# A change to a kernel

A Trainium2 kernel in Tile. Each change is traced through the code before it is run; then its result is given, and at the end why.

## The inputs

From the reference program:

~~~python
D_MODEL = 1024
BATCH = 1
SEQ = 256
DEPTH = 2
RWKV_HEADS = 8
RWKV_HEAD_DIM = 64
RWKV_WIDTH = RWKV_HEADS * RWKV_HEAD_DIM
DECAY_LORA = 64
ICLR_LORA = 64
VRES_LORA = 32
GATE_LORA = 128
RWKV_GN_EPS = 64e-5
MLA_HEADS = 8
QK_NOPE_DIM = 64
QK_ROPE_DIM = 32
MLA_QK_DIM = QK_NOPE_DIM + QK_ROPE_DIM
MLA_V_DIM = 64
MLA_WIDTH = MLA_HEADS * MLA_V_DIM
Q_LORA_RANK = 256
KV_LORA_RANK = 128
ROPE_THETA = 10000.0
Q_BLOCK = 128
GDN_HEADS = 8
GDN_K_DIM = 64
GDN_V_DIM = 64
GDN_WIDTH = GDN_HEADS * GDN_V_DIM
GDN_QKV = 2 * GDN_HEADS * GDN_K_DIM + GDN_HEADS * GDN_V_DIM
GDN_CONV = 4
GDN_CHUNK = 64
N_BRANCH = 3
FF_DENSE = 2816
N_EXPERTS = 8
TOP_K = 2
FF_EXPERT = 3584
MOE_BLOCK = 128
PLE_DIM = 256
NORM_EPS = 1e-6
RWKV_IN_SIZES = (RWKV_WIDTH, RWKV_WIDTH, RWKV_WIDTH, DECAY_LORA, ICLR_LORA, GATE_LORA)
MLA_IN_SIZES = (Q_LORA_RANK, KV_LORA_RANK, QK_ROPE_DIM)
GDN_IN_SIZES = (GDN_QKV, GDN_HEADS, GDN_HEADS, GDN_WIDTH)
RWKV_IN = sum(RWKV_IN_SIZES)
~~~

The reference program's inputs, by name, type and shape:

~~~text
x: float32 [1, 256, 1024]
p: float32 [2, 1, 256, 256]
positions: int32 [1, 256]
norm_mix_g: float32 [2, 1024]
w_in: float32 [2, 1024, 7344]
rwkv_mu: float32 [2, 1792]
rwkv_w0: float32 [2, 512]
rwkv_w_up: float32 [2, 64, 512]
rwkv_a0: float32 [2, 512]
rwkv_a_up: float32 [2, 64, 512]
rwkv_g_up: float32 [2, 128, 512]
rwkv_k_k: float32 [2, 512]
rwkv_k_a: float32 [2, 512]
rwkv_r_k: float32 [2, 8, 64]
rwkv_ln_g: float32 [2, 512]
rwkv_ln_b: float32 [2, 512]
vres_mu: float32 [1, 1024]
vres_down: float32 [1, 1024, 32]
vres_up: float32 [1, 32, 512]
vres_b: float32 [1, 512]
mla_q_norm_g: float32 [2, 256]
mla_kv_norm_g: float32 [2, 128]
mla_w_uq: float32 [2, 256, 768]
mla_w_ukv: float32 [2, 128, 1024]
mla_qk_norm_q: float32 [2, 96]
mla_qk_norm_k: float32 [2, 96]
gdn_conv_w: float32 [2, 4, 1536]
gdn_a_log: float32 [2, 8]
gdn_dt_bias: float32 [2, 8]
gdn_norm_g: float32 [2, 64]
w_br_rwkv: float32 [2, 512, 1024]
w_br_mla: float32 [2, 512, 1024]
w_br_gdn: float32 [2, 512, 1024]
w_out: float32 [2, 1024, 1024]
norm_ffn_g: float32 [2, 1024]
ffn_wg: float32 [1, 1024, 2816]
ffn_wu: float32 [1, 1024, 2816]
ffn_wd: float32 [1, 2816, 1024]
moe_router: float32 [1, 1024, 8]
moe_wg: float32 [1, 8, 1024, 3584]
moe_wu: float32 [1, 8, 1024, 3584]
moe_wd: float32 [1, 8, 3584, 1024]
ple_proj: float32 [2, 256, 1024]
ple_gate: float32 [2, 1024, 1024]
ple_norm_g: float32 [2, 1024]
~~~

## The kernel

This version passes the check below. Parts that the changes do not touch are left out, as marked.

~~~python
import math
from itertools import chain, cycle
from contextlib import ExitStack
import numpy as np
import concourse.bass as bass
import concourse.tile as tile
from concourse import mybir
F32 = mybir.dt.float32
F32R = mybir.dt.float32r
I32 = mybir.dt.int32
AF = mybir.ActivationFunctionType
OP = mybir.AluOpType
# ... lines 13 to 15 left out
D = 1024
# ... lines 17 to 28 left out
    _VC[_name] = (_n, _w)
    _n += _w
NV = _n
NZC = 29
# ... lines 33 to 44 stand in the diff
def weave(main, *fills, by=8):
    due = [0.0] * len(fills)
    for n, _ in enumerate(main):
        for i, (g, r) in enumerate(fills):
            due[i] += r[min(n // by, len(r) - 1)]
            while due[i] >= 1.0:
                next(g, None)
                due[i] -= 1.0
class Build:
    def __init__(self, tc, A, out, dbg=None, stop=None):
        self.tc, self.nc, self.A, self.out = tc, tc.nc, A, out
# ... lines 56 to 60 left out
    def chunk(self, src, buf=None):
        if buf and buf[2]:
            pool, tag, bufs = buf
            raw = pool.tile([128, 2048], F32, name="rawm", tag=tag, bufs=bufs)
            self.nc.sync.dma_start(raw, src)
            return [raw[:, 0:1024], raw[:, 1024:2048]]
        res = []
        for i in range(2):
            raw = self.rawp.tile([128, 1024], F32, name="raw", tag="raw")
            self.nc.sync.dma_start(raw, src[:, i * 1024:(i + 1) * 1024])
            res.append(raw)
        return res
    def split(self, raw):
        nc = self.nc
        h, l = (next(self.leads).tile([128, 1024], F32R, name=n, tag="H") for n in ("wh", "wl"))
        nc.scalar.copy(h, raw)
        nc.vector.tensor_sub(l, raw, h.bitcast(F32))
        return h, l
    def mm3(self, ps, wh, wl, xh, xl, first, last):
        nc = self.nc
        nc.tensor.matmul(ps, wh, xh, start=first, stop=False)
        nc.tensor.matmul(ps, wh, xl, start=False, stop=False)
        nc.tensor.matmul(ps, wl, xh, start=False, stop=last)
# ... lines 84 to 94 left out
    def rstd(self, out, ss, scale, eps):
        nc = self.nc
        shp = list(ss.shape)
        x = self.sm.tile(shp, F32, name="rs_x", tag="rs_x")
        t = self.sm.tile(shp, F32, name="rs_t", tag="rs_t")
        nc.vector.tensor_scalar(x, ss, scale, eps, op0=OP.mult, op1=OP.add)
        nc.scalar.activation(t, x, AF.Ln)
        nc.scalar.activation(out, t, AF.Exp, scale=-0.5)
        yield
        nc.vector.tensor_mul(t, out, out)
        nc.vector.tensor_mul(t, t, x)
        nc.vector.tensor_scalar(t, t, -0.5, 1.5, op0=OP.mult, op1=OP.add)
        nc.vector.tensor_mul(out, out, t)
    def warm(self, n, ps):
        for _ in range(n):
            self.nc.tensor.matmul(ps[:, 0:128], self.ones, self.ones, start=True, stop=True)
    def turn(self, src, tiles, tt, i, put=lambda x: x):
        for k in range(4 * i, 4 * i + 4):
            put(self.nc.tensor.transpose(tiles[2 * tt + i][:, k % 4], src[:, tt, k * 128:(k + 1) * 128], self.ident))
    def turned(self, tiles, uh, ul, put=lambda x: x):
        nc = self.nc
        for i in range(2):
            for tt in range(2):
                w = (slice(None), slice(4 * i, 4 * i + 4), slice(tt * 128, (tt + 1) * 128))
                after = put(nc.scalar.copy(uh[w], tiles[2 * tt + i]))
                put(nc.vector.tensor_sub(ul[w], tiles[2 * tt + i], uh[w].bitcast(F32)))
        return after
    def normalise(self, tt, out, gains):
        nc, seq = self.nc, self.seq
        while self.squares and self.squares[0][0] <= tt:
            self.square()
        ss, x, t, rs = (self.ss[:, tt, i:i + 1] for i in range(2, 6))
        seq(nc.scalar.activation(rs, ss, AF.Ln, scale=1.0 / D, bias=1e-6))
        last = seq(nc.scalar.activation(rs, rs, AF.Exp, scale=-0.5))
        if tt:
            yield
        seq(nc.vector.scalar_tensor_tensor(t, rs, x, rs, op0=OP.mult, op1=OP.mult))
        seq(nc.vector.scalar_tensor_tensor(rs, t, 1.5, rs, op0=OP.add, op1=OP.mult))
        for i in range(2):
            w = slice(i * 512, i * 512 + 512)
            self.normed = last, seq(nc.vector.scalar_tensor_tensor(out[:, tt, w], self.h[:, tt, w], rs, gains[:, w],
                                                                   op0=OP.mult, op1=OP.mult))
            yield
    def normalise_both(self, out, gains):
        steps = [self.normalise(tt, out, gains) for tt in range(2)]
        for tt in (0, 1, 0, 1, 1):
            next(steps[tt])
    def norm_split(self, hn, gains, uh, ul, tiles):
        with self.tc.high_priority():
            self.normalise_both(hn, gains)
            for tt in range(2):
                for i in range(2):
                    self.turn(hn, tiles, tt, i)
            return self.turned(tiles, uh, ul, self.seq)
    def mm_passes(self, outs, ws, uh, ul):
        for x, part, first, last in ((uh, 0, True, False), (ul, 0, False, False), (uh, 1, False, True)):
            for ps, w in zip(outs, ws):
                for k in range(8):
                    self.nc.tensor.matmul(ps, w[part][:, k * 128:(k + 1) * 128], x[:, k], start=first and k == 0,
# ... lines 154 to 160 left out
    def in_order(self, block, first):
        last = {}
        for i in block.instructions[first:]:
# ... lines 164 to 168 left out
    def behind(self, ins):
        st = ExitStack()
        for i in ins:
            st.enter_context(self.tc.issue_after(i.ins))
        return st
    def changed(self, tt, hf, junk):
        if (tt, hf) == (0, 0):
            self.ss = self.sm.tile([128, 2, 6], F32, name="ss", tag="ss", bufs=1)
        self.squares.append((tt, hf, junk))
    def square(self):
        nc, seq = self.nc, self.seq
        tt, hf, junk = self.squares.pop(0)
        seq(nc.scalar.activation(junk, self.h[:, tt, hf * 512:(hf + 1) * 512], AF.Square,
                                 accum_out=self.ss[:, tt, hf:hf + 1]))
        if hf:
            ss, x = self.ss[:, tt, 2:3], self.ss[:, tt, 3:4]
            seq(nc.vector.tensor_add(ss, self.ss[:, tt, 0:1], self.ss[:, tt, 1:2]))
            seq(nc.vector.tensor_scalar(x, ss, -0.5 / D, -0.5e-6, op0=OP.mult, op1=OP.add))
    def rows_mm(self, n, src, x, done, ahead=()):
# ... lines 188 to 190 left out
        for k in range(n):
            xh, xl = x(k)
            if k % 2 == 0:
                raw = ahead[k // 2] if k // 2 < len(ahead) else self.chunk(src(k // 2))
            wh, wl = self.split(raw[k % 2])
            if k >= n - 2:
                last.append((k, xh, xl, wh, wl))
# ... lines 198 to 201 left out
        for tt in range(2):
# ... lines 203 to 207 left out
    def row_pass(self, ps, k, tt, hf, xh, xl, wh, wl, first, last):
        mm, ts, w = self.nc.tensor.matmul, slice(tt * 128, (tt + 1) * 128), slice(hf * 512, (hf + 1) * 512)
        mm(ps, xh[:, ts], wh[:, w], start=first, stop=False)
        mm(ps, xh[:, ts], wl[:, w], start=False, stop=False)
        mm(ps, xl[:, ts], wh[:, w], start=False, stop=last)
    def add_h(self, tt, hf, ps, norm=True):
# ... lines 214 to 222 left out
    def setup(self):
        nc, tc, A = self.nc, self.tc, self.A
# ... lines 225 to 227 left out
        self.sm = ep(tc.tile_pool(name="sm", bufs=2))
        self.prev, self.squares = {}, []
        tc.keep_in_program_order(nc.scalar.preload_act_table_set("natural_log_exp_and_others"))
        self.h = self.hp.tile([128, 2, D], F32, name="h")
        for tt in range(2):
# ... lines 233 to 249 left out
        keep = self.keep = ep(tc.tile_pool(name="keep", bufs=1))
        early = keep.tile([128, 2048], F32, name="early", tag="early")
        self.vfirst = early[:, 0:1024].rearrange("p (j t) -> p j t", j=4)
        self.bo = early[:, 1920:2048]
# ... lines 254 to 264 left out
        nc.vector.tensor_scalar(self.mneg, self.m01[:, 64:128], -NEG, NEG, op0=OP.mult, op1=OP.add)
        self.mq = early[:, 1536:1920]
# ... lines 267 to 275 left out
        self.sel = early[:, 1024:1536].rearrange("p (j h m) -> p j h m", j=4, h=2)
# ... lines 277 to 281 left out
    def rope(self, after):
# ... lines 283 to 286 left out
        for tt in range(2):
# ... lines 288 to 297 left out
        nc.vector.tensor_scalar(nn, a0, 1.0 / two_pi, magic, op0=OP.mult, op1=OP.add)
        nc.vector.tensor_scalar(nn, nn, magic, None, op0=OP.subtract)
        for cc in (c1, c2, c3):
            nc.vector.scalar_tensor_tensor(a0, nn, -cc, a0, op0=OP.mult, op1=OP.add)
        a1 = ang[:, :, 1]
        hp_hi = math.pi / 2
        nc.vector.tensor_scalar(a1, a0, hp_hi, None, op0=OP.add)
        nc.vector.tensor_scalar(nn, a1, math.pi, -two_pi, op0=OP.is_gt, op1=OP.mult)
        nc.vector.tensor_tensor(a1, a1, nn, op=OP.add)
# ... lines 307 to 323 left out
    def psm(self, *shape):
        return self.pm.tile([128] + list(shape), F32, name="ps_m", tag="m")
    def psz(self, *shape):
        return self.pz.tile([128] + list(shape), F32, name="ps_z", tag="z")
    def psa(self, *shape):
        return self.pa.tile([128] + list(shape), F32, name="ps_a", tag="acc")
# ... lines 330 to 334 left out
        self.nc.tensor.matmul(ps, self.bo, src, start=True, stop=True)
# ... lines 336 to 345 left out
    def mixer(self, l):
        nc, tc, A = self.nc, self.tc, self.A
# ... lines 348 to 354 left out
        first = mt([128, 3 * D], "Z")
        gains, first = first[:, 0:D], first[:, D:3 * D]
        nc.sync.dma_start(gains, A["gmix"][l].partition_broadcast(128))
        hn = mt([128, 2, D], "A8")
# ... lines 359 to 362 left out
        raw = [first[:, 0:D], first[:, D:2 * D]]
        for i in range(2):
            nc.sync.dma_start(raw[i], A["wz"][l, 0, :, i * D:(i + 1) * D])
        small = {name: mt([128, n], name) for name, n in (("omu", 14), ("oka", 4), ("nw0", 4), ("na0", 16))}
# ... lines 367 to 369 left out
        after = self.norm_split(hn, gains, uh, ul, [f(4, 128) for f in (self.psm, self.psa) for _ in range(2)])
# ... lines 371 to 400 left out
        def zchunks(a, b):
            def split(c, fi):
# ... lines 403 to 405 left out
            def finish(c, fi, ps):
                if c < 17:
                    evac(2 * c + fi, ps[:, fi])
                elif fi:
                    g = X["gt"][(c - 17) // 4][(c - 17) % 4]
                    nc.scalar.activation(g, ps, AF.Exp, scale=-1.0)
                    self.sig_tail(g)
            raw, items = {}, [(c, fi) for c in range(a, b) for fi in range(2)]
# ... lines 414 to 481 left out
    def rwkv_pre(self, l):
        nc, v, A, X, f4, mt = self.nc, self.vec, self.A, self.X, self.f4, self.mt
# ... lines 484 to 495 left out
        def lora(*parts):
            for jp in range(2):
                sums = [self.psm(2, 256) for _ in parts]
# ... lines 499 to 535 left out
        rs = self.inv_norm(kk, 1e-12)
# ... lines 537 to 543 left out
        W = X["W"] = mt([128, 4, 4, 128], "W")
# ... lines 545 to 562 left out
        for j in range(4):
# ... lines 564 to 570 left out
            sums = [self.psm(4, 128) for _ in range(2)]
# ... lines 572 to 578 left out
            sums = [self.psm(3, 64) for _ in range(2)]
# ... lines 580 to 607 left out
        ps = self.psm(512)
# ... lines 609 to 628 left out
    def gdn_pre(self, l):
# ... lines 630 to 632 left out
        Z = self.Z
        rows = mt([128, 2, 256], "z2")
        be = rows[32:40, 0]
# ... lines 636 to 656 left out
        ps = self.psm(2, 8)
# ... lines 658 to 666 left out
        for x, extra in ((k, 0.0), (qq, -math.log(8.0)), (vv, None)):
# ... lines 668 to 671 left out
            if extra is not None:
                yield
                rs = self.inv_norm(x, 1e-12, extra)
# ... lines 675 to 679 left out
        for j in range(4):
# ... lines 681 to 685 left out
            pg = self.psm(2, 256)
# ... lines 687 to 778 left out
    def chain(self, l):
        nc, mt, X, Z = self.nc, self.mt, self.X, self.Z
        W, UV, BK, pcl = X["W"], X["UV"], X["BK"], X["pcl"]
# ... lines 782 to 786 left out
        st = lambda tag: mt([128, 4, 64], tag, bufs=2 if tag[0] == "S" else 1)
# ... lines 788 to 793 left out
        early = iter(())
        for c in range(4):
# ... lines 796 to 799 left out
            px, pg = ps[:, 0], ps[:, 1]
# ... lines 801 to 823 left out
            if c < 3:
# ... lines 825 to 835 left out
                if c:
                    nc.vector.tensor_tensor(Sn, pw, Sr, op=OP.add)
# ... lines 838 to 840 left out
            ps = self.psa(2, 4, 64)
# ... lines 842 to 852 left out
            if c == 1:
                early = self.rwkv_out(l, 0, self.Z[:, 0, 0])
            if c == 2:
                early = chain(early, self.gdn_out(l, 0, self.Z[:, 0, 1], self.Z[:, 0, 2]))
        rest(early)
# ... lines 858 to 864 left out
    def rwkv_out(self, l, th, sq):
# ... lines 866 to 868 left out
        ps = self.psa(4, 128)
        self.headsum(ps, y)
        nc.vector.scalar_tensor_tensor(y, ps, -1.0 / 64, y, op0=OP.mult, op1=OP.add)
        nc.scalar.activation(sq, y, AF.Square)
        yield
        ps = self.psa(4, 128)
        self.headsum(ps, sq)
        nc.scalar.activation(sq, ps, AF.Ln, scale=1.0 / 64, bias=64e-5)
# ... lines 877 to 883 left out
    def gdn_out(self, l, th, e, sq):
        nc, v, X = self.nc, self.vec, self.X
        while "silu" not in X:
# ... lines 887 to 890 left out
        ps = self.psa(4, 128)
# ... lines 892 to 896 left out
        nc.scalar.activation(sq, ps, AF.Ln, scale=1.0 / 64, bias=1e-6)
# ... lines 898 to 901 left out
    def post(self, l):
        X, mt = self.X, self.mt
        yield
        yield from self.rwkv_out(l, 1, mt([128, 4, 128], "BK2"))
        X["oa"] = self.hl4(X["ya"], "Z")
        self.tap(f"oa{l}", X["ya"])
        yield from self.gdn_out(l, 1, mt([128, 4, 128], "UV2"), mt([128, 4, 128], "BK2"))
        self.tap(f"oc{l}", X["yc"])
        X["oc"] = self.hl4(X["yc"], "Z", 1)
    def mla(self, l):
        nc, v, X, mt, A = self.nc, self.vec, self.X, self.mt, self.A
        cq, ckv, misc = X["cq"], X["ckv"], X["misc"]
        bb = lambda ap, n: ap.to_broadcast(n)
        big = mt([128, 3072], "cv")
        qkT = big[:, 0:2048].rearrange("p (a h t) -> p a h t", a=2, h=4)
        qT, kT = qkT[0:96, 0], qkT[0:96, 1]
        wq = big[:, 2048:2816]
        for x, n, name in ((cq, 2, "qng"), (ckv[:, None], 1, "kvng")):
            sq = mt([128, 2, 256], "k2a")
            nc.scalar.activation(sq[:, 0:n], x, AF.Square)
            ps = self.psm(256)
            for i in range(n):
                nc.tensor.matmul(ps, self.ones, sq[:, i], start=i == 0, stop=i == n - 1)
            rs = mt([128, 256], "k2b")
            nc.scalar.activation(rs, ps, AF.Ln, scale=1.0 / (128 * n), bias=1e-6)
            nc.scalar.activation(rs, rs, AF.Exp, scale=-0.5)
            for i in range(n):
                nc.vector.scalar_tensor_tensor(x[:, i], x[:, i], v(l, name, i), rs, op0=OP.mult, op1=OP.mult)
            yield
        with self.behind(self.normed):
# ... lines 932 to 940 left out
        pk = self.psm(2, 32)
        for tt in range(2):
# ... lines 943 to 948 left out
        for tt in range(2):
# ... lines 950 to 955 left out
        for hg in range(2):
# ... lines 957 to 961 left out
            for tt in range(2):
                ts = slice(tt * 128, (tt + 1) * 128)
                pq = self.psm(512)
# ... lines 965 to 969 left out
                ss = mt([128, 2, 4], "mss", bufs=2)
                nc.scalar.activation(sq, pqv, AF.Square)
                nc.vector.tensor_reduce(ss[:, 0], sq, axis=AX.X, op=OP.add)
# ... lines 973 to 979 left out
                pk = self.psm(2, 4, 64)
# ... lines 981 to 983 left out
                nc.vector.tensor_reduce(ss[:, 1], sk, axis=AX.X, op=OP.add)
                nc.vector.tensor_scalar(ss[:, 1], ss[:, 1], kss[:, tt:tt + 1], None, op0=OP.add)
                nc.scalar.copy(vt[:, tt].rearrange("p (h d) -> p h d", h=4), pk[:, 1])
                rs = mt([128, 2, 4], "mrsd", bufs=2)
                rest(self.rstd(rs, ss, 1.0 / 96, 1e-6))
                nc.vector.tensor_scalar(qs[:, tt], rs[:, 0], 96.0 ** -0.5, None, op0=OP.mult)
# ... lines 990 to 992 left out
                nc.vector.tensor_tensor(kn, kn, bb(rs[:, 1, :, None], [128, 4, 96]), op=OP.mult)
                yield
                for src, dst in ((qn, qT), (kn, kT)):
                    ps = self.psm(4, 128)
# ... lines 997 to 1001 left out
            def score(h):
                P = Ps[h] = mt([128, 384], ("k2a", "k2b", "sq")[h % 3])
                sc = self.psm(384)
                nc.tensor.matmul(sc[:, 0:128], qT[:, h, 0:128], kT[:, h, 0:128], start=True, stop=True)
                nc.tensor.matmul(sc[:, 128:384], qT[:, h, 128:256], kT[:, h, 0:256], start=True, stop=True)
                nc.vector.tensor_tensor(P, sc, self.mq, op=OP.add)
                mxs = Ms[h] = mt([128, 4], "mxs", bufs=2)
                parts = (P[:, 0:128], P[:, 128:384])
                for tt in range(2):
                    nc.vector.tensor_reduce(mxs[:, tt:tt + 1], parts[tt], axis=AX.X, op=OP.max)
                nc.vector.scalar_tensor_tensor(mxs[:, 0:2], mxs[:, 0:2], -1.0, qs[:, :, h], op0=OP.mult, op1=OP.mult)
                for tt in range(2):
                    nc.scalar.activation(parts[tt], parts[tt], AF.Exp, scale=qs[:, tt, h:h + 1],
                                         bias=mxs[:, tt:tt + 1], accum_out=mxs[:, 2 + tt:3 + tt])
                nc.vector.reciprocal(mxs[:, 2:4], mxs[:, 2:4])
                for tt in range(2):
                    nc.scalar.activation(parts[tt], parts[tt], AF.Copy, scale=mxs[:, 2 + tt:3 + tt])
            def turn(h):
                P = Ps[h]
                ps = self.psm(384)
# ... lines 1022 to 1028 left out
            for hp in range(2):
# ... lines 1030 to 1035 left out
                po = self.psm(256)
                for vs, w, part, first in ((0, slice(0, 256), slice(0, 256), True), (1, slice(128, 256), slice(256, 384), False)):
                    for h in (2 * hp, 2 * hp + 1):
                        nc.tensor.matmul(po[64 * (h % 2):64 * (h % 2) + 64, w], vt[:, vs, h * 64:(h + 1) * 64],
                                         Ps[h][:, part], start=first, stop=not first)
# ... lines 1041 to 1046 left out
    def merge(self, l):
        nc, A, X, mt = self.nc, self.A, self.X, self.mt
# ... lines 1049 to 1052 left out
        for bi, name in enumerate(("ob_", "oa", "oc")):
            while name not in X:
                yield
            oh, ol = X[name]
            raw, late = {}, []
            def split(i):
                if i % 2 == 0:
                    raw[i] = self.chunk(A["wbr"][l, bi, i // 2])
                    if l and bi == 1:
                        self.load_ahead()
                return self.split(raw[i // 2 * 2][i % 2])
            def finish(f, ps):
                s = slice(2 * f, 2 * f + 2)
                g, a = X["gt"][bi][f], acc[f]
                if bi == 0:
                    nc.vector.tensor_tensor(a, ps, g, op=OP.mult)
                else:
                    nc.vector.tensor_tensor(g, ps, g, op=OP.mult)
                    nc.vector.tensor_add(a, a, g)
                if bi == 2:
                    nc.scalar.copy(mh[:, s], a)
                    nc.vector.tensor_sub(ml[:, s], a, mh[:, s].bitcast(F32))
            ready = split(0)
            for f in range(4):
                wh, wl = ready
                if f < 3:
                    ready = split(f + 1)
                ps = self.psz(2, 256)
# ... lines 1081 to 1084 left out
                late.append((f, ps))
                if f:
                    finish(*late.pop(0))
                if f == 3:
                    finish(*late.pop(0))
                yield
    def hidden(self, pg, pu, shape):
        nc = self.nc
        hid = self.fx.tile(shape, F32, name="hid", tag="hid", bufs=2)
        nc.scalar.activation(hid, pg, AF.Silu)
        nc.vector.tensor_tensor(hid, pu, hid, op=OP.mult)
        return hid
    def ffn_dense(self):
        nc, A, fx = self.nc, self.A, self.fx
# ... lines 1099 to 1105 stand in the diff
        self.norm_split(hn, gains, uh, ul, [self.psa(4, 128) for _ in range(4)])
        next(embed)
        def gate(f):
            raw = self.chunk(A["wff"][f])
            ps = self.psz(2, 256)
            for fi in range(2):
                if ahead:
                    self.zmm(raw, fi, ps[:, fi], uh, ul)
                else:
                    self.mm_passes([ps[:, fi]], [self.split(raw[fi])], uh, ul)
            hid = self.hidden(ps[:, 0], ps[:, 1], [128, 256])
            hh = fx.tile([128, 256], F32R, name="hh", tag="hh", bufs=4)
            hl = fx.tile([128, 256], F32R, name="hl", tag="hl", bufs=4)
# ... lines 1119 to 1122 left out
        def x(k):
            while len(ahead) < min(k // 2 * 2 + 4, 22):
                if ahead:
                    next(embed, None)
                with self.behind([] if ahead else self.normed):
                    ahead.append(gate(len(ahead)))
            return ahead[k]
        self.accs = lambda: [self.psa(512) for _ in range(4)]
        self.rows_mm(22, lambda c: A["wfd"][c], x, lambda *a: self.add_h(*a, norm=False))
        self.tap("hf0", self.h)
    def embed_loads(self, l, both):
        nc, A = self.nc, self.A
        gp, pT = both[:, 0:1024], both[:, 1024:1536].rearrange("p (k t) -> p k t", k=2)
# ... lines 1136 to 1189 stand in the diff
        uh = fx.tile([128, 8, 256], F32R, name="uh", **nb)
        nb = dict(tag="ul") if l == 0 else dict(tag="xl", bufs=2)
        ul = fx.tile([128, 8, 256], F32R, name="ul", **nb)
        with self.tc.high_priority():
            tiles = [f(4, 128) for f in (self.psm, self.psz) for _ in range(2)]
# ... lines 1195 to 1198 left out
        def done(tt, hf, ps):
            w = slice(hf * 512, (hf + 1) * 512)
            g = fx.tile([128, 512], F32, name="pg", tag="hid", bufs=2)
            with self.tc.high_priority():
# ... lines 1203 to 1207 left out
                if (tt, hf) == (1, 1) and not last:
                    seq(nc.scalar.preload_act_table_set("natural_log_exp_and_others"))
                seq(nc.vector.scalar_tensor_tensor(g, g, 1.0, self.e[:, tt, w], op0=OP.add, op1=OP.mult))
                seq(nc.vector.scalar_tensor_tensor(self.h[:, tt, w], g, 0.5, self.h[:, tt, w], op0=OP.mult, op1=OP.add))
                if not last:
                    self.changed(tt, hf, ps)
# ... lines 1214 to 1220 stand in the diff
        rt = tile("rt", [128, 8, 8])
# ... lines 1222 to 1227 stand in the diff
        nc.gpsimd.affine_select(lt, lt, pattern=[[1, 128]], compare_op=OP.is_gt, fill=0.0, base=0, channel_multiplier=-1)
        nc.gpsimd.memset(low, 1.0)
        nc.gpsimd.affine_select(low, low, pattern=[[1, 8], [-1, 8]], compare_op=OP.is_gt, fill=0.0, base=0, channel_multiplier=0)
        nc.gpsimd.iota(slots, pattern=[[1, 128]], base=0, channel_multiplier=0, allow_small_or_imprecise_dtypes=True)
        uth, utl = tile("uth", [128, 2, D], F32R), tile("utl", [128, 2, D], F32R)
# ... lines 1233 to 1240 stand in the diff
            turn = lambda tt, i: self.turn(u2, tiles, tt, i, seq)
            def logits(tt, i):
                for k in range(4 * i, 4 * i + 4):
                    last = seq(mm(pl[:, tt], xT[:, k, tt * 128:(tt + 1) * 128], rt[:, k], start=k == 0, stop=k == 7))
# ... lines 1245 to 1249 left out
            copy(0, 1)
            for i in range(2):
                logits(0, i)
                turn(1, i)
# ... lines 1254 to 1259 stand in the diff
        nc.scalar.copy(ltr, lt)
        nc.scalar.copy(ones, self.ones)
        nc.scalar.copy(uth[:, 1], u2[:, 1])
        lg = tile("lg", [128, 2, 8])
# ... lines 1264 to 1268 left out
        nc.vector.tensor_tensor(ceq, ceq, bb(low[:, None], [128, 2, 8, 8]), op=OP.mult)
        nc.vector.tensor_add(cmp, cmp, ceq)
        rk = tile("rank", [128, 2, 8])
        nc.vector.tensor_reduce(rk, cmp, axis=AX.X, op=OP.add)
# ... lines 1273 to 1279 stand in the diff
        mm(pp[:, 1], ones, m[:, 0], start=False, stop=True)
        mm(pp[:, 2], ones, m[:, 0], start=True, stop=False)
# ... lines 1282 to 1288 stand in the diff
        nc.vector.tensor_tensor(pos, pp[:, 0:2], pos, op=OP.add)
        wt = tile("wt", [128, 8, 8])[:, 0:2]
# ... lines 1291 to 1298 stand in the diff
            nc.vector.tensor_copy(self.cnti, cnt)
            mx = tile("lmax", [128, 48])[:, 0:2]
            nc.vector.tensor_reduce(mx, lg, axis=AX.X, op=OP.max)
            nc.vector.tensor_tensor(wt, lg, bb(mx[:, :, None], [128, 2, 8]), op=OP.subtract)
            nc.scalar.activation(wt, wt, AF.Exp)
            nc.vector.tensor_mul(wt, wt, m)
# ... lines 1305 to 1311 stand in the diff
        if self.general:
            most = nc.values_load(self.cnti[0:1, 0:1], min_val=0, max_val=256)
            with tc.If(most > 128):
                self.experts(1)
        self.tap("hf1", self.h)
    def dispatch(self, e0, blk):
        nc, fx, M = self.nc, self.fx, self.M
        oh = fx.tile([128, 2, 256], F32R, name="oh", tag="oh", bufs=2)
        for tt in range(2):
            for i in range(2):
                nc.vector.tensor_scalar(oh[:, tt, i * 128:(i + 1) * 128], M["slots"], float(128 * blk),
                                        M["pos"][:, tt, e0 + i:e0 + i + 1], op0=OP.add, op1=OP.is_equal)
        yield
        xh = fx.tile([128, 8, 256], F32R, name="xh", tag="xh", bufs=2)
        xl = fx.tile([128, 8, 256], F32R, name="xl", tag="xl", bufs=2)
        ot = fx.tile([128, 2, 2, 128], F32R, name="ot", tag="ot", bufs=2)
        self.X[e0 // 2] = xh, xl, ot
        sums = cycle([self.psm] if e0 else [self.psm, self.psz])
        for kp in range(4):
            for src, dst in ((M["uth"], xh), (M["utl"], xl)):
                ps = next(sums)(2, 256)
# ... lines 1333 to 1338 left out
        ps = self.psm(2, 2, 128)
# ... lines 1340 to 1354 left out
        A = self.A
        return A["wmd"][e, 2 * n + i // 2] if w == "down" else A["wmg"][e, n, w == "up", i // 2]
    def load_ahead(self):
        c = len(self.raws)
        if c < len(EARLY):
            self.raws[c] = self.chunk(self.source(*self.halves()[2 * c]), (self.keep, EARLY[c], 1))
            self.busy[EARLY[c]] = [c]
    def experts(self, blk):
        nc, A, fx = self.nc, self.A, self.fx
        mm = nc.tensor.matmul
        X, HID, HT, ACC, PS = self.X, {}, {}, {}, {}
        block = nc.cur_bb.bb
        halves = self.halves()
        due = [[] for _ in range(len(halves) + 30)]
        raws, splits = self.raws, []
# ... lines 1370 to 1376 stand in the diff
                key, src = loads[0]
                if key == "pgate":
                    buf = (self.rawm, "rawm", NB)
                else:
                    buf = self.nextbuf = self.nextbuf or next(ring)
                busy = self.busy.setdefault(buf[1], [])
                if len(busy) == dict(raw=NR // 2, rawm=NB).get(buf[1], 1):
                    if busy[0] in raws:
                        return
                    busy.pop(0)
                busy.append(key)
                loads.pop(0)
                raws[key] = self.chunk(src, buf)
                if key == "pgate":
                    self.ahead.append(raws.pop(key))
                else:
                    self.nextbuf = None
        def split():
            j = len(splits)
            if j < len(halves):
                load()
                splits.append(self.split(raws[j // 2][j % 2]))
# ... lines 1399 to 1408 stand in the diff
            splits[j] = None
            if w == "down":
                hh, hl = HT[e, n]
                if n == 0 and i == 0:
                    ACC[e] = [self.psz(512) for _ in range(2)]
                for hf in range(2):
                    ws = slice(hf * 512, (hf + 1) * 512)
                    ps, f, z = ACC[e][hf], n == 0 and i == 0, n == 6 and i == 3
                    mm(ps, hh[:, i], wh[:, ws], start=f, stop=False)
                    mm(ps, hh[:, i], wl[:, ws], start=False, stop=False)
                    mm(ps, hl[:, i], wh[:, ws], start=False, stop=z)
                if n == 6 and i == 3:
                    after(j, 0, lambda: bring(e))
                return
            xh, xl, _ = X[e // 2]
            sl = slice((e % 2) * 128, (e % 2) * 128 + 128)
            if i == 0:
                PS[w] = self.psa(512)
            ps = PS[w]
            for ki in range(2):
                k, ws = 2 * i + ki, slice(ki * 512, (ki + 1) * 512)
                mm(ps, xh[:, k, sl], wh[:, ws], start=k == 0, stop=False)
                mm(ps, xh[:, k, sl], wl[:, ws], start=False, stop=False)
                mm(ps, xl[:, k, sl], wh[:, ws], start=False, stop=k == 7)
            if w == "up" and i == 3:
                g, u = PS["gate"], PS["up"]
                after(j, 0, lambda: HID.update({(e, n): self.hidden(g, u, [128, 512])}))
                after(j, TURN, lambda: turn(e, n))
                if e % 2 and n == 1 and e < NE - 1:
                    st = self.dispatch(e + 1, blk)
                    for t in range(10):
                        after(j, 1 + t, lambda: next(st))
        def after(j, lag, fn):
            due[j + lag].append(fn)
        def turn(e, n):
            hid = HID.pop((e, n))
            pt = self.psm(4, 128)
            for i in range(4):
                nc.tensor.transpose(pt[:, i], hid[:, i * 128:(i + 1) * 128], self.ident)
            hh = fx.tile([128, 4, 128], F32R, name="hh", tag="hh", bufs=2)
            hl = fx.tile([128, 4, 128], F32R, name="hl", tag="hl", bufs=2)
# ... lines 1450 to 1452 left out
        def bring(e):
            acc, ot = ACC.pop(e), X[e // 2][2]
            yh, yl = (lambda t: (t[:, 0], t[:, 1]))(self.fy.tile([128, 2, D], F32R, name="yhl", tag="yhl"))
# ... lines 1456 to 1459 left out
            def add(tt, hf):
                ws = slice(hf * 512, (hf + 1) * 512)
                ps = self.psm(512)
                mm(ps, ot[:, e % 2, tt], yh[:, ws], start=True, stop=False)
                mm(ps, ot[:, e % 2, tt], yl[:, ws], start=False, stop=True)
                nc.vector.scalar_tensor_tensor(self.h[:, tt, ws], ps, self.M["wt"][:, tt, e:e + 1], self.h[:, tt, ws],
                                               op0=OP.mult, op1=OP.add)
            for t, (tt, hf) in enumerate(((0, 0), (0, 1), (1, 0), (1, 1))):
# ... lines 1468 to 1475 stand in the diff
                split()
            next(st0)
        for j in range(len(due)):
            at = j
            for _ in range((4, 2, 2, 0, 1)[j] if j < 5 else 0):
                next(st0)
# ... lines 1482 to 1492 stand in the diff
    def run(self, general=True):
        tc = self.tc
        self.general = general
        with ExitStack() as st:
            self.ep = st.enter_context
            self.setup()
            self.raws, self.busy, self.ahead = {}, {}, []
            self.ep(self.pools(rawp=NR, hlp=8 - NR))
            self.ring = cycle([None])
            self.leads = cycle([self.hlp])
            for l in range(L):
# ... lines 1504 to 1507 left out
                with self.pools(**(dict(rawm=NB, fy=1, hlm=NH) if l else {}), fx=1, pz=-2, pm=-2, pa=-4):
# ... lines 1509 to 1512 left out
                    else:
                        big, small = [(self.rawm, "rawm", NB)], [(self.rawp, "raw", 0)]
                        self.leads = cycle([self.hlp] * (8 - NR) + [self.hlm] * NH)
                        more = [(self.fy, "yhl", 1)] + [(self.fx, t, 2) for t in ("xh", "xl")]
# ... lines 1517 to 1523 stand in the diff
                if self.stop == f"layer{l}":
                    return
    def pools(self, **kw):
        st = ExitStack()
        for name, bufs in kw.items():
            self.npool = getattr(self, "npool", 0) + 1
            p = self.tc.tile_pool(name=f"{name}{self.npool}", bufs=abs(bufs), **({"space": PSUM} if bufs < 0 else {}))
            setattr(self, name, st.enter_context(p))
        return st
def layout(I):
    I = {k: np.asarray(v) for k, v in I.items()}
    A = {}
    c = np.ascontiguousarray
    A["x"] = c(I["x"][0].reshape(2, 128, D).transpose(1, 0, 2))
# ... lines 1538 to 1541 left out
    z = lambda n: np.zeros((L, D, n), w.dtype)
    parts = [cut(1536, 1792), cut(512, 1024), cut(0, 512), cut(1024, 1536),
# ... lines 1544 to 1547 left out
    w = np.concatenate(parts, axis=2)
# ... lines 1549 to 1552 left out
    rows = lambda a, n: c(a.reshape(a.shape[0], n, 2, 128, D).transpose(0, 1, 3, 2, 4)).reshape(a.shape[0], n, 128, 2048)
# ... lines 1554 to 1561 left out
    A["wpp"] = rows(I["ple_proj"], 1)[:, 0]
    A["pT"] = c(I["p"][:, 0].reshape(L, 256, 2, 128).transpose(0, 3, 2, 1))
# ... lines 1564 to 1587 left out
    A["vecs"] = c(np.concatenate([cols(a) for _, a in T_], axis=2).transpose(1, 0, 2))
    return A
def kernel(**inputs):
    import concourse.bacc as bacc
    from concourse.bass_utils import run_bass_kernel_spmd
    nc = bacc.Bacc("TRN2", target_bir_lowering=False, num_devices=1)
    arrays = {f"in_{k}_dram": v for k, v in layout(inputs).items()}
    A = {k[3:-5]: nc.dram_tensor(k, v.shape, mybir.dt.from_np(v.dtype), kind="ExternalInput").ap() for k, v in arrays.items()}
    out = nc.dram_tensor("out_0_dram", (128, 2, D), F32, kind="ExternalOutput").ap()
# ... lines 1597 to 1600 left out
    return np.ascontiguousarray(y.transpose(1, 0, 2)).reshape(1, T, D)
~~~

## The check

Each version is built for the chip and then run in the instruction-level simulator with its race detector on. The run must end, and the outputs must be finite and agree with the reference within bounds. A version can fail by a data race, a semaphore race, a deadlock, NaN or inf, wrong values, a read of memory that it has not written, or a refusal by the build. The simulator fills memory that was never written with NaN and refuses most reads of bytes that still belong to an earlier tile. Tile gives a tile its slot at its first write; tiles of one tag take their slots in the order in which the code first writes them, while other ready work may be reordered; a deadlock over slots is found when the kernel is built.

## Change 1, to the kernel above

~~~diff
--- before.py
+++ after.py
@@ -33,12 +33,11 @@
 RATE = [[[0.9, 0.6, 1.04], [0.31, 0.22, 0.66], [0.3, 0.23, 0.38, 0.3, 0.3], [0.39, 0.25, 0.08, 0.12, 0.29], [2.4, 2.8, 2.8, 2.7], [1.4, 1.0, 0.8, 0.6], [1.0, 1.0, 1.0, 1.0, 1.0, 1.0], [0.0, 1.0, 1.0, 1.0]], [[0.55, 0.85, 1.15], [0.18, 0.12, 0.47], [0.3, 0.3, 0.3, 0.45, 0.3], [0.41, 0.71, 0.1, 0.0, 0.5], [2.7, 2.7, 2.7, 2.7], [0.5, 0.5, 0.5, 0.5], [1.0, 1.0, 1.0, 1.0, 1.0, 1.0], [0.0, 1.0, 1.0, 1.0]]]
 LATE = 1
 FROM = [6, 8]
-WARM = 14, 8, 6
 WARMX = 12, 14
-NB, NH, NR = 5, 2, 3
+NB, NH, NR = 4, 2, 3
 SOON = set("cv pp ob t0 gate t1 bon zv4 gxs z2 cq k2a k2b UV2 UV3 BK2 Sr Sg sq misc ckv tab xr ug xg".split())
 EARLY = ("W", "C8", "early")
-LEAD, TURN, EMBED = 3, 2, 300
+LEAD, TURN = 3, 2
 def rest(g):
     for _ in g:
         pass
@@ -1099,7 +1098,7 @@
         hn = fx.tile([128, 2 * D + 16], F32, name="hn", tag="hn")[:, 0:2 * D].rearrange("p (t d) -> p t d", t=2)
         uh = fx.tile([128, 8, 256], F32R, name="uh", tag="uh")
         ul = fx.tile([128, 2096], F32R, name="ul", tag="ul")[:, 0:2048].rearrange("p (k t) -> p k t", k=8)
-        embed = self.ple_embed(0)
+        embed = self.embed_first()
         next(embed)
         gains = fx.tile([128, D], F32, name="gains", tag="gains")
         nc.sync.dma_start(gains, A["gffn"][0].partition_broadcast(128))
@@ -1136,54 +1135,47 @@
         nc.sync.dma_start(pT, A["pT"][l])
         nc.sync.dma_start(gp, A["gple"][l].partition_broadcast(128))
         return gp, pT
-    def ple_embed(self, l, raw=None):
+    def ple_embed(self, l, gp, pT, raw):
         nc, fx = self.nc, self.fx
-        if l:
-            gp, pT = self.embed_loads(l, self.fy.tile([128, 2048], F32, name="pg", tag="yhl"))
-            yield
-            raw = raw()
-        else:
-            gp, pT, raw = self.embed0
-        e = self.e = fx.tile([128, 2, D], F32, name="e", tag="e" if l == 0 else "hn")
+        e = self.e = fx.tile([128, 2, D], F32, name="e", tag="e")
         ss = self.sm.tile([128, 2, 2], F32, name="ess", tag="ess")
         rs = self.sm.tile([128, 2], F32, name="ers", tag="ers")
         s2 = self.sm.tile([128, 2], F32, name="es2", tag="es2")
-        def products(tt, hf, ps):
-            for k in range(2):
-                nc.tensor.matmul(ps, pT[:, k, tt * 128:(tt + 1) * 128], raw[k][:, hf * 512:hf * 512 + 512],
-                                 start=k == 0, stop=k == 1)
-        def scaled(tt, hf, ps):
+        parts = [(tt, hf) for tt in range(2) for hf in range(2)]
+        def product(i, ps):
+            (tt, hf), k = parts[i // 2], i % 2
+            nc.tensor.matmul(ps, pT[:, k, tt * 128:(tt + 1) * 128], raw[k][:, hf * 512:hf * 512 + 512],
+                             start=k == 0, stop=k == 1)
+        def scaled(i, ps):
+            tt, hf = parts[i]
             w = slice(hf * 512, (hf + 1) * 512)
             sq = fx.tile([128, 512], F32, name="esq", tag="hid", bufs=2)
             nc.scalar.activation(sq, ps, AF.Square, accum_out=ss[:, tt, hf:hf + 1])
             nc.vector.tensor_tensor(e[:, tt, w], ps, gp[:, w], op=OP.mult)
-        parts = [(tt, hf) for tt in range(2) for hf in range(2)]
-        if l:
-            for p in parts:
-                ps = self.psm(512)
-                products(*p, ps)
-                yield
-                scaled(*p, ps)
-        else:
-            sums = [self.psm(512), self.psm(512), self.psz(512)]
-            for p, ps in zip(parts, sums):
-                products(*p, ps)
-            yield
-            with self.behind(self.normed):
-                for p, ps in zip(parts, sums):
-                    scaled(*p, ps)
-            yield
-            sums = self.psm(512)
-            products(*parts[3], sums)
-            yield
-            scaled(*parts[3], sums)
-        yield
-        nc.vector.tensor_tensor(s2, ss[:, :, 0], ss[:, :, 1], op=OP.add)
-        if l:
-            self.nc.scalar.preload_act_table_set("natural_log_exp_and_others")
-        yield from self.rstd(rs, s2, 1.0 / D, 1e-6)
-        for tt in range(2):
-            nc.vector.tensor_scalar(e[:, tt], e[:, tt], rs[:, tt:tt + 1], None, op0=OP.mult)
+        def finish():
+            nc.vector.tensor_tensor(s2, ss[:, :, 0], ss[:, :, 1], op=OP.add)
+            yield from self.rstd(rs, s2, 1.0 / D, 1e-6)
+            for tt in range(2):
+                nc.vector.tensor_scalar(e[:, tt], e[:, tt], rs[:, tt:tt + 1], None, op0=OP.mult)
+            yield
+        return product, scaled, finish()
+    def embed_first(self):
+        product, scaled, finish = self.ple_embed(0, *self.embed0)
+        sums = [self.psm(512), self.psm(512), self.psz(512)]
+        for i in range(6):
+            product(i, sums[i // 2])
+        yield
+        with self.behind(self.normed):
+            for i, ps in enumerate(sums):
+                scaled(i, ps)
+        yield
+        ps = self.psm(512)
+        for i in (6, 7):
+            product(i, ps)
+        yield
+        scaled(3, ps)
+        yield
+        yield from finish
     def ple(self, l, last):
         nc, A, fx, seq = self.nc, self.A, self.fx, self.seq
         nb = dict(tag="uh") if l == 0 else dict(tag="xh", bufs=2)
@@ -1214,7 +1206,7 @@
             if last:
                 nc.sync.dma_start(self.out[:, tt, w], self.h[:, tt, w])
         self.rows_mm(8, lambda c: A["wpg"][l, c], lambda k: (uh[:, k], ul[:, k]), done, self.ahead if last else [])
-    def moe_route(self, split):
+    def moe_route(self, split, load):
         nc, A, fx, seq, mm = self.nc, self.A, self.fx, self.seq, self.nc.tensor.matmul
         bb = lambda ap, n: ap.to_broadcast(n)
         tile = lambda name, shape, dt=F32: fx.tile(shape, dt, name=name, tag=name)
@@ -1222,6 +1214,9 @@
         nc.sync.dma_start(rt, A["router"])
         gB = self.hlm.tile([128, D], F32, name="gB", tag="H")
         nc.sync.dma_start(gB, A["gffn"][1].partition_broadcast(128))
+        gp, pT = self.embed_loads(1, self.fy.tile([128, 2048], F32, name="pg", tag="yhl"))
+        load()
+        product, scaled, finish = self.ple_embed(1, gp, pT, self.raws["embed"])
         low, lt, ltr, ones = tile("low", [128, 8, 8]), tile("lt", [128, 128]), tile("ltr", [128, 128], F32R), tile("onr", [128, 128], F32R)
         slots = tile("slots", [128, 128])
         nc.gpsimd.memset(lt, 1.0)
@@ -1233,8 +1228,10 @@
         u2 = fx.tile([128, 2, D], F32, name="hn", tag="hn")
         xT = fx.tile([128, 8, 256], F32, name="xT", tag="xh", bufs=2)
         tiles = [self.psa(4, 128) for _ in range(4)]
-        spare = self.psz(512)
-        self.warm(WARM[0], spare)
+        sums = [self.psz(512) for _ in range(2)]
+        self.warm(2, sums[1])
+        for i in range(3):
+            product(i, sums[i // 2])
         with self.tc.high_priority():
             self.normalise_both(u2, gB)
             pl = self.psm(2, 8)
@@ -1254,6 +1251,7 @@
                 copy(1, i)
                 if i == 0:
                     nc.scalar.copy(uth[:, 0], u2[:, 0])
+            scaled(0, sums[0])
             nc.vector.tensor_sub(utl[:, 0], u2[:, 0], uth[:, 0].bitcast(F32))
             logits(1, 0)
             last = logits(1, 1)
@@ -1273,7 +1271,9 @@
         m = tile("msel", [128, 2, 8], F32R)
         nc.vector.tensor_scalar(m, rk, 2.0, None, op0=OP.is_lt)
         with self.behind([last]):
-            self.warm(WARM[1], spare)
+            sums += [self.psa(512) for _ in range(2)]
+            for i in range(3, 6):
+                product(i, sums[i // 2])
         pp = self.psm(3, 8)
         mm(pp[:, 0], ltr, m[:, 0], start=True, stop=True)
         mm(pp[:, 1], ltr, m[:, 1], start=True, stop=False)
@@ -1282,7 +1282,9 @@
         last = mm(pp[:, 2], ones, m[:, 1], start=False, stop=True)
         nc.vector.tensor_sub(utl[:, 1], u2[:, 1], uth[:, 1].bitcast(F32))
         with self.behind([last]):
-            self.warm(WARM[2], spare)
+            for i in range(6, 8):
+                product(i, sums[i // 2])
+        del self.raws["embed"]
         m = m.bitcast(F32)
         pos = tile("spos", [128, 2, 8])
         nc.vector.tensor_scalar(pos, m, -1000.0, 1000.0, op0=OP.mult, op1=OP.add)
@@ -1291,8 +1293,11 @@
         self.M = dict(uth=uth, utl=utl, pos=pos, wt=wt, slots=slots)
         first = self.dispatch(0, 0)
         next(first)
+        scaled(1, sums[1])
         for _ in range(LEAD):
             split()
+        for i in (2, 3):
+            scaled(i, sums[i])
         def weights():
             cnt, self.cnti = tile("cnt", [128, 1]), tile("cnti", [128, 1], I32)
             nc.vector.tensor_reduce(cnt, pp[:, 2], axis=AX.X, op=OP.max)
@@ -1305,7 +1310,7 @@
             nc.vector.tensor_reduce(mx, wt, axis=AX.X, op=OP.add)
             nc.vector.reciprocal(mx, mx)
             nc.vector.tensor_tensor(wt, wt, bb(mx[:, :, None], [128, 2, 8]), op=OP.mult)
-        return first, weights
+        return first, weights, finish
     def moe(self):
         nc, tc = self.nc, self.tc
         self.experts(0)
@@ -1370,7 +1375,7 @@
         ring = self.ring if blk == 0 else cycle([(self.rawp, "raw", 0)])
         loads = [(c, self.source(*halves[2 * c])) for c in range(len(halves) // 2) if c not in raws]
         if blk == 0:
-            loads.insert(EMBED // 2 - len(raws), ("embed", A["wpp"][1]))
+            loads.insert(0, ("embed", A["wpp"][1]))
             loads += [("pgate", A["wpg"][1, c]) for c in range(4)]
         def load():
             while loads:
@@ -1399,10 +1404,6 @@
                 if j % 2:
                     del raws[j // 2]
             load()
-        def embed():
-            yield from self.ple_embed(1, lambda: raws["embed"])
-            del raws["embed"]
-            yield
         def products(j):
             w, e, n, i = halves[j]
             wh, wl = splits[j]
@@ -1468,8 +1469,10 @@
                 after(at, (2 + t) if e < NE - 1 else 1, lambda tt=tt, hf=hf: add(tt, hf))
         first = len(block.instructions)
         if blk == 0:
-            st0, weights = self.moe_route(split)
+            st0, weights, finish = self.moe_route(split, load)
             due[4].append(weights)
+            due[3].append(lambda: next(finish))
+            due[5].append(lambda: next(finish))
         else:
             st0 = self.dispatch(0, blk)
             for _ in range(LEAD):
@@ -1482,11 +1485,6 @@
             if j < len(halves):
                 products(j)
                 split()
-                if blk == 0 and j == EMBED - 24:
-                    st = embed()
-                    after(j, 0, lambda: next(st))
-                    for t in range(7):
-                        after(j, 24 - LEAD + t, lambda: next(st))
             for fn in due[j]:
                 fn()
         self.in_order(block, first)
@@ -1517,7 +1515,7 @@
                         early = [(self.keep, t, 1) for t in EARLY]
                         more2 = more + [(self.fx, "hn", 1)]
                         self.ring = chain(big * NB + more + small + more2[3:], (early + big * NB + more2 + small) * 2,
-                                          cycle(early + big * NB + small))
+                                          cycle(early + big * NB + [(self.fx, "hn", 1)] + small))
                         self.X, self.nextbuf = {}, None
                         self.moe()
                         self.ple(l, True)
~~~

### Trace

1. The diff in order.
 - Constants: `WARM` and `EMBED` go; `NB` goes from 5 to 4 (rawm slots of 2048*4 = 8192 B).
 - `ffn_dense`: `embed` comes from `embed_first()`.
 - `ple_embed` takes `gp, pT, raw` and returns `product, scaled, finish()`. Tile `e` uses tag "e" in both layers, where layer 1 used "hn".
 - `moe_route(split, load)`: `embed_loads` into fy tag "yhl", then `load()`, then `ple_embed(1, ...)`, all ahead of `u2`. Warm matmuls become embedding products in two psz and two psa tiles.
 - `experts`: "embed" is inserted at index 0 of `loads`, the late `embed()` generator is gone, and `finish` is stepped from `due[3]` and `due[5]`.
 - `run`: the cyclic tail of the ring gains `(self.fx, "hn", 1)`.

2. Space in layer 1. `rawm` shrinks by 8192 B per partition. Tag "e" in fx adds 2*1024*4 = 8192 B. The sum does not move, so no space total is needed.

3. `embed_first` for layer 0. Three sums take products 0 to 5, with `i // 2` picking the part and `i % 2` the half of K. Each part gets `start=k == 0`, `stop=k == 1`, as before. Then come `scaled` 0 to 2 behind `self.normed`, products 6 and 7, `scaled(3, ps)`, and `finish`. The same operands sit under the same names; `rawp` is not needed. It closes.

4. The early `load()`. Does it fetch "embed" alone? Its loop is `while loads:` and it returns only at `if busy[0] in raws: return`, when the next buffer of the ring is full of a live chunk. So it runs as far as the ring allows. `self.raws` holds 0, 1, 2 from `load_ahead`, in W, C8 and early (`EARLY`), with `busy` set for each. Hence `loads` is embed, 3, 4, 5, 6, and so on.

5. The ring by hand. It is `chain(big * NB + more + small + more2[3:], (early + ...) * 2, ...)`. `more` has three entries, so `more2[3:]` is `[(self.fx, "hn", 1)]`. The trips of the first call:
 - embed, 3, 4, 5 go to rawm; its busy length reaches 4, and each trip finds it below `NB` = 4.
 - 6 goes to yhl, 7 to xh, 8 to xl. The limit for each is the default 1, and each busy list is empty.
 - 9 goes to raw; limit `NR // 2` = 1, list empty.
 - 10 goes to hn; limit 1, list empty, so the load is issued through `pool.tile([128, 2048], F32, name="rawm", tag=tag, bufs=bufs)` and `dma_start`.
 - 11 draws W; `busy["W"]` is [0] and 0 is in `raws`, so the call returns, with `nextbuf` kept.
 So chunk 10 is written into tag "hn" by this call.

6. Chunk 6 in "yhl" against `pg`. `pg` is written first by `embed_loads`, and the slot count is 1. Chunk 6 waits for the last readers of `gp` and `pT`, which are `scaled(3)` and product 7. Those read `raws["embed"]`, whose DMA stands before chunk 6 on the sync queue, so chunk 6's wait needs nothing behind it on that queue as far as the weights go. Whether `scaled(3)` can run depends on what stands before it, followed below.

7. Tag "xh", two slots. Chunk 7 has one, `xT` the other, and the first dispatch's `xh` is third. It takes the slot of `xT` once `logits` have read it, or of chunk 7 after its split. `xT` is dead before dispatch needs `xh`. This closes without a cycle of its own.

8. Tag "hn", one slot. After the call to `load()` the code reaches `u2 = fx.tile([128, 2, D], F32, name="hn", tag="hn")`. Its first write is in `normalise`, through `self.normalise_both(u2, gB)`, later in code order than chunk 10's DMA. Formerly the first `load()` ran inside `split()` in the `LEAD` loop, after `u2` had been written and read, so the chunk was the one to wait. Now the first writer in the tag is the chunk, and `u2` is behind it.

 When is chunk 10 released? Its readers are the two `self.split(raws[j // 2][j % 2])` calls for j = 20 and j = 21. The question is whether those can run without `u2`.

9. Splits by hand. Each `split()` takes two tiles of tag "H" from the leads, which cycle `[self.hlp] * (8 - NR) + [self.hlm] * NH`: 5 + 2 = 7 slots, one of hlm's also used by `gB`. So about three splits fit before any release. An H tile is released by the matmuls in `products(j)`, which read `wh` and `wl`. For j = 0 these also read `xh, xl, _ = X[e // 2]`, written by `dispatch(0, 0)` from `M["uth"]`, `M["utl"]` and `M["pos"]`. `uth` comes from `nc.scalar.copy(uth[:, 0], u2[:, 0])`, and `pos` from logits over `xT`, the transposes of `u2`. So no product runs before `u2` is written, H stays full after roughly half 2, and halves 20 and 21 are far out of reach.

 Could reordering by the scheduler help? Tiles of one tag are first written in code order, so `u2` cannot overtake chunk 10 in "hn", nor can the splits of 20 and 21 overtake earlier H tiles. The cycle is: `u2` waits for chunk 10's slot; that waits for splits 20 and 21; those wait for H slots; those wait for products 0 onward; those wait for dispatch; that waits for `u2`.

10. Other places, briefly. `del self.raws["embed"]` comes after the last product is traced, and `busy["rawm"]` then pops its first entry. The two later `psa` sums take slots after `tiles`, four in all, which are freed after the copies. `finish` yields inside `rstd` and once at its end, so `due[3]` and `due[5]` step it twice without StopIteration: the first stops at the `yield` of `rstd`, the second at the final `yield`. None of these fails earlier.

11. Weighing. Space and operands hold. The slot cycle in tag "hn" is met on every schedule, because both orders that would break it are fixed by code order. It appears while slots are being assigned, before any value is computed. The forecast is a deadlock found when the kernel is built.

Verdict before the run: it deadlocks (chance of passing: 3 in 100).

### Result

The version deadlocked.

~~~text
DeadlockException: Deadlock detected!
Tile rawm_10808 (needed by I-10809, InstDMACopy from kernel.py::64) is waiting for a slot of tag 'W' of pool 'keep' (bufs=1); all of that tag's slots are held by rawm_10122.
Tile rawm_10858 (needed by I-10859, InstDMACopy from kernel.py::64) is waiting for a slot of tag 'C8' of pool 'keep' (bufs=1); all of that tag's slots are held by rawm_10229.
Tile rawm_11190 (needed by I-11191, InstDMACopy from kernel.py::64) is waiting for a slot of tag 'early' of pool 'keep' (bufs=1); all of that tag's slots are held by rawm_10860.
Tile rawm_10660 (needed by I-10661, InstDMACopy from kernel.py::64) is waiting for a slot of tag 'yhl' of pool 'fy18' (bufs=1); all of that tag's slots are held by pg_10649.
Tile rawm_10862 (needed by I-10863, InstDMACopy from kernel.py::64) is waiting for a slot of tag 'rawm' (without tag= or offset=, a tile's tag is its name) of pool 'rawm17' (bufs=4); all of that tag's slots are held by rawm_10652, rawm_10654, rawm_10656, rawm_10658.
Tile raw_11114 (needed by I-11115, InstDMACopy from kernel.py::69) is waiting for a slot of tag 'raw' (without tag= or offset=, a tile's tag is its name) of pool 'rawp1' (bufs=3); all of that tag's slots are held by raw_10666, raw_10668, raw_11112.
Tile hn_10688 (needed by I-10705, InstTensorScalarPtr from kernel.py::134) is waiting for a slot of tag 'hn' (without tag= or offset=, a tile's tag is its name) of pool 'fx20' (bufs=1); all of that tag's slots are held by rawm_10670.
If the tiles on a line above must be live at the same time, raise bufs= for their tag or give some of them another tag.
  line 1595, in kernel: with tile.TileContext(nc) as tc:
~~~

## Trying a fix

Steps 8 and 9 found it: `hn_10688`, needed by I-10705, is `u2`; `rawm_10670`, which holds the only "hn" slot, is chunk 10 from the early `load()`. That call must be bounded before "hn"; `NB` trips fill rawm with embed, 3, 4 and 5.

~~~diff
--- before.py
+++ after.py
@@ -1216,5 +1216,5 @@
         nc.sync.dma_start(gB, A["gffn"][1].partition_broadcast(128))
         gp, pT = self.embed_loads(1, self.fy.tile([128, 2048], F32, name="pg", tag="yhl"))
-        load()
+        load(NB)
         product, scaled, finish = self.ple_embed(1, gp, pT, self.raws["embed"])
         low, lt, ltr, ones = tile("low", [128, 8, 8]), tile("lt", [128, 128]), tile("ltr", [128, 128], F32R), tile("onr", [128, 128], F32R)
@@ -1378,6 +1378,7 @@
             loads.insert(0, ("embed", A["wpp"][1]))
             loads += [("pgate", A["wpg"][1, c]) for c in range(4)]
-        def load():
-            while loads:
+        def load(trips=-1):
+            while loads and trips:
+                trips -= 1
                 key, src = loads[0]
                 if key == "pgate":
~~~

Chunks 6 to 10 are now first written from the `LEAD` splits, after `u2` and `xT`, so the chunk in "hn" waits for `u2` instead. The default of -1 never reaches zero, so other calls run as before. Chunk 6 still waits for `scaled(3)`, which needs only splits of chunks 0 and 1 before it. The remaining risk is a later ring or PSUM conflict that the first deadlock hid, partly in left-out lines. Chance of passing: 82 in 100.

The patched version passed the check.

The check passes, so the patch cures the fault; nothing was run on a chip. Both texts number chunks one too high: `load_ahead` runs for `i` 0 and 2, leaving chunks 0 and 1. "`rawm_10670` ... is chunk 10" should be 9, "embed, 3, 4 and 5" embed, 2, 3 and 4, "Chunks 6 to 10" 5 to 9, and "Chunk 6" 5. It takes 5 to 9 out of the early call, though only 9 took "hn".

## Why change 1 failed

The rule is that a tag's slots go out in the code order of first writes, so a borrower must not take the only slot that a later tile of the tag could get when the borrower's own release depends on that tile. Before the change the first `load()` ran from `split()`, after `u2` was written, so the borrowing chunk waited for `u2`. `load(NB)` restores that order for "hn" and keeps the early load of "embed".

On a chip. The build stops while the instructions are being ordered, so no program exists and nothing reaches a chip.

The trace in hindsight. Steps 5, 8 and 9 decided it: the ring walk to "hn", the order of first writes, and the chain from the splits back to `u2`. Step 4 is false in one point: `self.raws` held only chunks 0 and 1. As printed, `merge` calls `load_ahead` twice, for i = 0 and i = 2 of `bi == 1`, and the message has 'early' held by `rawm_10860`, a load traced just after `rawm_10858` for C8, not by a chunk loaded ahead. So the chunk numbers from 3 upwards in steps 4 to 9 are one too high: the chunk in "hn" is 9, with halves 18 and 19, and the raw pair is chunk 8. The walk and the cycle do not change.

Step 9's picture of full H slots is not what the message shows: no line waits for tag 'H', and W is still held by `rawm_10122`, chunk 0, so not even halves 0 and 1 had both been split; the printed lines do not show what held them.

Step 1 is inexact: `self.warm(2, sums[1])` still issues two warm matmuls. In step 6 only the products read `raws["embed"]`; `scaled(3)` reads their sum and `gp`. Step 6 left open whether `scaled(3)` can run. The wait for yhl was a consequence: the patched version passes with `pg` and its readers unchanged. Steps 7 and 9 rest partly on left-out dispatch lines.

To carry over. When a prefetch call that fills tiles round a ring of borrowed tags is moved earlier, list every tag that it now fills, and check that each later tile of that tag whose result those loads need to be released can still get a slot, either a free one or one whose release does not depend on that tile. Tag "xh" has two slots: in the patched version a chunk is first written there before the dispatch's `xh`, and the check passes, because the slot of `xT` comes free.
